# A change to a kernel

A Trainium2 kernel in Tile. Each change is traced through the code before it is run; then its result is given, and at the end why.

## The inputs

From the reference program:

~~~python
D_MODEL = 1024
BATCH = 1
SEQ = 1024
DEPTH = 1
GRID_W = 64
MEM_LEN = 256
ML_HEADS = 4
ML_WIDTH = D_MODEL // 2
ML_DIM = ML_WIDTH // ML_HEADS
ML_CHUNK = 128
NA_HEADS = 8
NA_WIDTH = D_MODEL - ML_WIDTH
NA_DIM = NA_WIDTH // NA_HEADS
NA_ROWS = 8
NA_COLS = 16
XA_HEADS = 4
XA_DIM = D_MODEL // XA_HEADS
D_FF = 128 * ((8 * D_MODEL // 3 + 127) // 128)
IN_COLS = 4 * ML_WIDTH + 4 * ML_HEADS + 3 * NA_WIDTH
DN_ALPHA = (2.0 * DEPTH) ** 0.25
DN_BETA = (8.0 * DEPTH) ** -0.25
LN_EPS = 1e-5
kernel_name = "hybrid_mlstm_natten_encoder"
_drawn_inputs = setup_inputs
def setup_inputs(seed: int = 0) -> dict:
    key = jax.random.key(seed)
    ks = jax.random.split(key, 28)
    L = DEPTH
    nrm = lambda k, shape: jax.random.normal(k, shape, jnp.float32)
    fb = jnp.linspace(3.0, 6.0, ML_HEADS, dtype=jnp.float32)
    f_fwd = 4 * ML_WIDTH + ML_HEADS
    f_bwd = 4 * ML_WIDTH + 3 * ML_HEADS
    b_in = 0.02 * nrm(ks[5], (L, IN_COLS))
    b_in = b_in.at[:, f_fwd:f_fwd + ML_HEADS].add(fb).at[:, f_bwd:f_bwd + ML_HEADS].add(fb)
    return {
        'x': nrm(ks[0], (BATCH, SEQ, D_MODEL)),
        'mem': nrm(ks[1], (BATCH, MEM_LEN, D_MODEL)),
        'ln_in_w': 1.0 + 0.02 * nrm(ks[2], (D_MODEL,)),
        'ln_in_b': 0.02 * nrm(ks[3], (D_MODEL,)),
        'w_in': nrm(ks[4], (L, D_MODEL, IN_COLS)) * D_MODEL ** -0.5,
        'b_in': b_in,
        'ml_norm_w': 1.0 + 0.02 * nrm(ks[6], (L, ML_WIDTH)),
        'na_rpb': 0.02 * nrm(ks[7], (L, NA_HEADS, 2 * NA_ROWS - 1, 2 * NA_COLS - 1)),
        'w_mix_out': nrm(ks[8], (L, D_MODEL, D_MODEL)) * (D_MODEL ** -0.5 * DN_BETA),
        'b_mix_out': 0.02 * nrm(ks[9], (L, D_MODEL)),
        'ln1_w': 1.0 + 0.02 * nrm(ks[10], (L, D_MODEL)),
        'ln1_b': 0.02 * nrm(ks[11], (L, D_MODEL)),
        'w_xq': nrm(ks[12], (L, D_MODEL, D_MODEL)) * D_MODEL ** -0.5,
        'w_xkv': nrm(ks[13], (L, D_MODEL, 2 * D_MODEL)) * D_MODEL ** -0.5,
        'w_xo': nrm(ks[14], (L, D_MODEL, D_MODEL)) * (D_MODEL ** -0.5 * DN_BETA),
        'b_xo': 0.02 * nrm(ks[15], (L, D_MODEL)),
        'ln2_w': 1.0 + 0.02 * nrm(ks[16], (L, D_MODEL)),
        'ln2_b': 0.02 * nrm(ks[17], (L, D_MODEL)),
        'w_up': nrm(ks[18], (L, D_MODEL, 2 * D_FF)) * D_MODEL ** -0.5,
        'b_up': 0.02 * nrm(ks[19], (L, 2 * D_FF)),
        'w_dw': nrm(ks[20], (L, 3, 2 * D_FF)) * 3.0 ** -0.5,
        'b_dw': 0.02 * nrm(ks[21], (L, 2 * D_FF)),
        'w_down': nrm(ks[22], (L, D_FF, D_MODEL)) * (D_FF ** -0.5 * DN_BETA),
        'b_down': 0.02 * nrm(ks[23], (L, D_MODEL)),
        'ln3_w': 1.0 + 0.02 * nrm(ks[24], (L, D_MODEL)),
        'ln3_b': 0.02 * nrm(ks[25], (L, D_MODEL)),
    }
def setup_inputs(seed=0):
    import zlib
    import numpy as np
    out = dict(_drawn_inputs(seed))
    spreads = {}
    factors = {'ml_norm_w': 21.518,
     'na_rpb': 171.859,
     'b_mix_out': 11.62,
     'ln1_w': 2.793,
     'ln1_b': 2.737,
     'b_xo': 3.286,
     'ln2_w': 2.724,
     'ln2_b': 2.698,
     'b_up': 6.462,
     'b_dw': 6.243,
     'b_down': 13.011,
     'ln3_w': 23.203,
     'ln3_b': 22.851}
    for name, (base, spread) in spreads.items():
        noise = np.random.default_rng([zlib.crc32(name.encode()), seed]).standard_normal(out[name].shape)
        drawn = base * np.exp(spread * noise) if base else spread * noise
        out[name] = jnp.asarray(drawn.astype(out[name].dtype))
    for name, factor in factors.items():
        out[name] = (out[name] * factor).astype(out[name].dtype)
    return out
~~~

## The kernel

This version passes the check below. Parts that the changes do not touch are left out, as marked.

~~~python
from contextlib import ExitStack, nullcontext
from functools import partial
import concourse.bass as bass
import concourse.tile as tile
from concourse import mybir
from concourse._compat import with_exitstack
F32 = mybir.dt.float32
F32R = mybir.dt.float32r
BF = mybir.dt.bfloat16
F16 = mybir.dt.float16
I32 = mybir.dt.int32
AF = mybir.ActivationFunctionType
OP = mybir.AluOpType
PSUM = bass.MemoryType.PSUM
D = 1024
SEQ = 1024
MEM = 256
NT = 8
FF = 2816
NFF = FF // 128
ALPHA = 2.0 ** 0.25
EPS = 1e-5
WP = 1088
BIG = 1e30
def mix(tc, anchor, main, total, fill, ftotal, lag, start=None):
    done = fdone = 0.0
    anchor[0] = start
    names = []
    more = True
    for cost in main:
        done += cost
        names.append(anchor[0])
        at = names[-1 - lag] if len(names) > lag else None
        while more and fdone / ftotal < done / total and at is not None:
            with tc.issue_after(at.ins):
                c = next(fill, None)
            if c is None:
                more = False
            else:
                fdone += c
    run(fill)
def run(gen):
    for _ in gen:
        pass
@with_exitstack
def encoder(ctx, tc, I, out):
    nc = tc.nc
    V, A, G, T, S = nc.vector, nc.scalar, nc.gpsimd, nc.tensor, nc.sync
    anchor = [None]
    def bcast_row(ap, n, off=0):
        return bass.AP(tensor=ap.tensor, offset=ap.offset + off, ap=[[0, 128], [1, n]])
    consts = ctx.enter_context(tc.tile_pool(name="consts", bufs=1, reuse_waits="tile"))
    vecs = ctx.enter_context(tc.tile_pool(name="vecs", bufs=1, reuse_waits="tile"))
    wp = ctx.enter_context(tc.tile_pool(name="weights", bufs=1, reuse_waits="tile"))
    xp = ctx.enter_context(tc.tile_pool(name="acts", bufs=1, reuse_waits="tile"))
# ... lines 56 to 62 stand in the diff
        key = "mem" if name == "tk" else name
        turn[key] = turn.get(key, -1) + 1
        tag = SET[name][turn[key] % len(SET[name])]
        return pp.tile([128, 512], F32, name=name, tag=tag, bufs=NB[tag])
    def tbank():
        return pp.tile([128, 512], F32, name="tp", tag="tp", bufs=2).rearrange("p (k t) -> p k t", k=4)
    def dscratch(name, shape, dt=F32):
        return dram.tile(shape, dt, name=name)
    h0_d = dscratch("h_0", [SEQ, D])
    part0_d = dscratch("part0", [SEQ, D])
    part1_d = dscratch("part1", [SEQ, D])
    h2_d = dscratch("h_2", [SEQ, D])
    mo_d = dscratch("mo", [SEQ, 512])
    nv_d = dscratch("nv", [SEQ, 512])
    nqk_d = dscratch("nqk", [8, 128, SEQ])
    kq_d = dscratch("kq", [2, 128, 8, D], F16)
    vo_d = dscratch("vo", [2, 128, 8, D], F16)
    mrow_d = dscratch("mrow", [64, 128])
    irow_d = dscratch("irow", [64, 128])
    ident = consts.tile([128, 128], F32, name="ident")
    G.memset(ident, 0.0)
    G.affine_select(ident, ident, pattern=[[-1, 128]], compare_op=OP.not_equal, fill=1.0, base=0,
                    channel_multiplier=1)
    mhalf = consts.tile([128, 4], F32, name="mhalf")
    V.memset(mhalf, -0.5)
    bcol = consts.tile([128, 16], F32, name="bcol")
    S.dma_start(bcol, I["b_col"])
    def vec(i, name):
        t = vecs.tile([128, D], F32, name=f"vec{i}", tag=f"vec{i}")
        S.dma_start(t, bcast_row(I[name], D))
        return t
    def wload(src, a, b, eng=None, raw=None):
        n = a * b
        if raw is None:
            raw = wp.tile([128, WP], F32, name="wraw", tag="wraw", bufs=2)
        hi = wp.tile([128, 1024], F32R, name="whi", tag="whi", bufs=5)
        lo = wp.tile([128, 1024], F32R, name="wlo", tag="wlo", bufs=5)
        r3 = raw[:, :n]
        S.dma_start(r3, src)
        A.activation(hi[:, :n], r3, AF.Copy)
        (eng or G).tensor_tensor(lo[:, :n], r3, hi[:, :n].bitcast(F32), OP.subtract)
        return (hi[:, :n].rearrange("p (a b) -> p a b", a=a), lo[:, :n].rearrange("p (a b) -> p a b", a=a))
    def wload16(src, a, b, s, pool=False, raw=None):
        if raw is None:
            raw = wp.tile([128, WP], F32, name="wraw", tag="wraw", bufs=2)[:, :a * b]
        hi, lo = (wp.tile([128, a * b], F16, name=t, tag=t, bufs=5) for t in ("whi", "wlo"))
        S.dma_start(raw, src)
        if pool:
            A.activation(hi, raw, AF.Copy, scale=s)
            G.tensor_scalar(raw, raw, s, None, op0=OP.mult)
            G.tensor_tensor(lo, raw, hi, OP.subtract)
# ... lines 114 to 135 left out
    def pow2(b, e, to=None):
        p, s = to or (col(), col())
        V.tensor_scalar(b, b, 2.0 ** -20, None, op0=OP.max)
        V.tensor_scalar(p.bitcast(I32), b.bitcast(I32), 0x7F800000, None, op0=OP.bitwise_and)
        V.tensor_scalar(s.bitcast(I32), p.bitcast(I32), -1.0, float((2 * 127 + e) << 23), op0=OP.mult, op1=OP.add)
        return p, s
    def amax_all(am, b, idt):
        pb = bank("mx")[:, :128]
        T.matmul(pb, bass.AP(tensor=am.tensor, offset=am.offset, ap=[am.ap[0], [0, 128]]), idt, start=True, stop=True)
        V.tensor_reduce(b, pb, axis=mybir.AxisListType.X, op=OP.max)
    def scale_of(cols, e):
        am = col()
        V.tensor_reduce(am, cols, axis=mybir.AxisListType.X, op=OP.max)
        b = col()
        amax_all(am, b, ident)
        return pow2(b, e)
    def ln_bound(w_t, b_t):
        m = col(2)
        V.tensor_reduce(m[:, 0:1], w_t, axis=mybir.AxisListType.X, op=OP.max, apply_absolute_value=True)
        V.tensor_reduce(m[:, 1:2], b_t, axis=mybir.AxisListType.X, op=OP.max, apply_absolute_value=True)
# ... lines 156 to 158 left out
    def split16(hi, lo, src, s):
        A.activation(hi, src, AF.Copy, scale=s)
        return V.scalar_tensor_tensor(lo, src, s, hi, op0=OP.mult, op1=OP.subtract)
    def survey_gen(pool, src, tag):
        for ap, i in src:
            t = pool.tile(list(ap.shape), F32, name="sv", tag=tag)
            S.dma_start(t, ap)
            V.tensor_reduce(sums[:, i:i + 1], t if len(ap.shape) == 2 else t.rearrange("p a c -> p (a c)"),
                            axis=mybir.AxisListType.X, op=OP.max, apply_absolute_value=True)
# ... lines 168 to 171 left out
    def half_view(s):
        return tuple(t.rearrange("p (k t) -> p k t", k=8) for t in s)
    def mm3(ps, lh, ll, rh, rl, first, last, skip=False):
        T.matmul(ps, lh, rh, start=first, stop=False, skip_group_check=skip)
        T.matmul(ps, lh, rl, start=False, stop=False, skip_group_check=skip)
        return T.matmul(ps, ll, rh, start=False, stop=last, skip_group_check=skip)
    def split(hi, lo, src):
        A.activation(hi, src, AF.Copy)
        V.tensor_tensor(lo, src, hi.bitcast(F32), OP.subtract)
    def ln_tile(r, w_t, b_t, small, late=False, hold=None, eps=EPS, parts=1, pieces=2):
        st = small.tile([128, pieces, 6], F32, name="lnst", tag=f"lnst{pieces}", bufs=3 if pieces == 2 else 1)
        with (tc.issue_after(hold.ins) if hold is not None else nullcontext()):
            for i in range(pieces):
                V.bn_stats(st[:, i, :], r[:, i * D // pieces:(i + 1) * D // pieces])
        mv = small.tile([128, 2], F32, name="lnmv", bufs=3)
        V.bn_aggr(mv, st)
# ... lines 188 to 190 left out
        if late and w_t is None:
            return V.tensor_scalar(r, r, mv[:, 0:1], rs[:, 0:1], op0=OP.subtract, op1=OP.mult)
        if late:
            for i in range(parts):
                c = slice(i * D // parts, (i + 1) * D // parts)
                V.scalar_tensor_tensor(r[:, c], r[:, c], mv[:, 0:1], w_t[:, c], op0=OP.subtract, op1=OP.mult)
# ... lines 197 to 199 left out
        A.activation(r, r, AF.Identity, scale=rs[:, 0:1], bias=rs[:, 1:2])
        if w_t is None:
# ... lines 202 to 205 left out
    def to_T(h, dst, tt):
        dh, dl = dst[tt // 4]
        o = (tt % 4) * 128
        for q in range(2):
            pt = tbank()
            for k in range(4):
                T.transpose(pt[:, k, :], h[:, (4 * q + k) * 128:(4 * q + k + 1) * 128], ident)
            split(dh[:, 4 * q:4 * q + 4, o:o + 128], dl[:, 4 * q:4 * q + 4, o:o + 128], pt)
    def to_T16(h, dst, tt, s):
        hi, lo = dst[tt // 4]
        o = (tt % 4) * 128
        for q in range(2):
            pt = tbank()
            for k in range(4):
                T.transpose(pt[:, k, :], h[:, (4 * q + k) * 128:(4 * q + k + 1) * 128], ident)
            split16(hi[:, 4 * q:4 * q + 4, o:o + 128], lo[:, 4 * q:4 * q + 4, o:o + 128], pt, s)
    with ExitStack() as ca:
        yml = None
        with ExitStack() as cm:
# ... lines 225 to 232 left out
            Bp = [xp.tile([128, 4096], F32, name="B" + "eo"[a], tag="X2" + "hl"[a]).bitcast(F16).rearrange(
                "p (n q k t) -> p n q k t", n=2, q=2, k=4) for a in range(2)]
            Aop = {f"B{q + 1}{a + 1}": (Bp[a][:, 0, q], Bp[a][:, 1, q]) for a in range(2) for q in range(2)}
            def tok(k, tt):
                o = slice(tt // 2 * 128, tt // 2 * 128 + 128)
                return tuple(Bp[tt % 2][:, n, k // 4, k % 4, o] for n in range(2))
            def bound_of(raws, junk):
                l1 = smallA.tile([128, 2], F32, name="l1", tag="l1", bufs=3)
                for i, r in enumerate(raws):
                    A.activation(junk[i], r, AF.Abs, accum_out=l1[:, i:i + 1])
# ... lines 243 to 245 left out
            def scale_by(l1, f=1.0):
                b = smallA.tile([128, 4], F32, name="us", tag="us", bufs=6)
                amax_all(l1, b[:, 0:1], ident)
# ... lines 249 to 251 left out
            def chunk_gen(src, n, out, raw=None):
                if raw is None:
                    raw = [wp.tile([128, WP], F32, name="wraw", tag="wraw", bufs=2)[:, :4 * n] for i in range(2)]
                for i in range(2):
                    S.dma_start(raw[i], src[i])
                yield
                if n > 256:
                    h, l = ([wp.tile([128, 4 * n], F16, name=t_, tag=t_, bufs=5) for i in range(2)]
                            for t_ in ("whi", "wlo"))
                else:
                    h, l = ([t_[:, :1024], t_[:, 1024:]] for t_ in (wp.tile([128, 2048], F16, name=n_, tag=n_, bufs=5)
                                                                    for n_ in ("whi", "wlo")))
# ... lines 264 to 268 left out
                out.append(([tuple(t_.rearrange("p (k c) -> p k c", k=4) for t_ in (h[i], l[i])) for i in range(2)], c))
# ... lines 270 to 280 left out
            def gate_gen():
# ... lines 282 to 290 left out
                A.activation(tmp, tmp, AF.Exp, scale=-1.0)
                V.tensor_scalar(tmp, tmp, 1.0, None, op0=OP.add)
                A.activation(tmp, tmp, AF.Ln)
                V.tensor_tensor(lf, lf, tmp, OP.subtract)
                yield
                pc = bank("s")
                T.matmul(pc[:, 0:32], triU, lf[:, 0:32], start=True, stop=True)
                T.matmul(pc[:, 32:64], triL, lf[:, 32:64], start=True, stop=True)
# ... lines 299 to 312 left out
                for s in (1, 2, 4, 8, 16, 32, 64):
                    a_, b_ = cx[cur], cx[1 - cur]
# ... lines 315 to 322 left out
                pr = bank("s")
# ... lines 324 to 364 left out
            cu = {}
            def cu_prep(u, home=None):
                if u > 3:
                    return
                raw = [wp.tile([128, WP], F32, name="wraw", tag="wraw", bufs=2)[:, :1024] for i in range(2)]
# ... lines 370 to 381 left out
                if home is not None:
                    t_ = home()
                    S1, S2, S3, S4 = (t_[:, i] for i in range(4))
                else:
                    S1, S2 = (mw.tile([128, 512], F32, name="ev2", tag="ev2", bufs=2) for i in range(2))
# ... lines 387 to 405 left out
            def cu_take(u, ps, row, a, add):
                f = 2 * (u % 2) + row
                i = f + (4 if u < 2 else 0)
                for hf in range(2):
                    dst = qk[hf][1 if u < 2 else 0][:, f].rearrange("p (j a t) -> p a j t", a=2, t=128)[:, a]
                    src = ps.rearrange("p (j t) -> p j t", t=128)[:, 2 * hf:2 * hf + 2]
# ... lines 412 to 415 left out
            def units_gen(first):
# ... lines 417 to 419 left out
                for u in range(4):
                    next(nxt, None)
                    X, Z, W = bank("cu"), bank("cu"), bank("cu")
# ... lines 423 to 449 left out
            with ExitStack() as c2:
                mm = c2.enter_context(tc.tile_pool(name="mem", bufs=1, reuse_waits="tile"))
                mT = [mm.tile([128, 8, 256], F32R, name="memT" + n, tag="memT" + n) for n in "hl"]
                raw = mm.tile([128, 8, 256], F32, name="memraw", tag="xv")
                xk = mm.tile([128, 8, 256], F32, name="xk", tag="xk")
# ... lines 455 to 460 left out
                with ExitStack() as c1:
# ... lines 462 to 497 left out
                    def norm_b(tt):
# ... lines 499 to 502 left out
                        for q in range(2):
                            pt = tbank()
# ... lines 505 to 558 left out
                    xv = None
# ... lines 560 to 580 left out
                    xv = mm.tile([128, 8, 256], F32, name="xvr", tag="xv")
# ... lines 582 to 606 left out
                T24, T13 = (xp.tile([128, 4096], F32, name="T" + x_, tag=x_).bitcast(F16).rearrange(
                    "p (n k t) -> p n k t", n=4, k=4) for x_ in ("X1h", "X1l"))
# ... lines 609 to 643 left out
                def kv_gen():
# ... lines 645 to 649 left out
                    for n in range(8):
# ... lines 651 to 654 left out
                        st = mm.tile([128, 4096], F16, name="stage", tag="memT" + "hl"[n % 2]).rearrange(
                            "p (n x) -> p n x", n=2)
                        xh, xl = pairs["xk" if n < 4 else "xv"]
# ... lines 658 to 726 left out
            mw = cm.enter_context(tc.tile_pool(name="mw", bufs=1, reuse_waits="tile"))
# ... lines 728 to 734 left out
            def k_weighted(c, d):
                pt = tbank()
                for h in range(4):
                    T.transpose(pt[:, h, :], kc(c)[:, h, :], ident)
                kw = mw.tile([128, 4, 128], F32, name="kw", tag="kw", bufs=2)
                for h in range(4):
                    k = d * 32 + c * 4 + h
                    A.activation(kw[:, h, :], pt[:, h, :], AF.Copy, scale=ekw[:, k:k + 1])
                return kw
            def state(c, d, kw, prev, new, name):
                for hp in range(2):
                    ps = bank(name)[:, :258].rearrange("p (h e) -> p h e", h=2)
                    for i in range(2):
                        anchor[0] = T.matmul(ps[:, i, :], kw[:, 2 * hp + i, :], Vc(c)[:, 2 * hp + i, :], start=True,
                                             stop=True)
                    for i in range(2):
                        h = 2 * hp + i
                        k = d * 32 + c * 4 + h
                        if prev is None:
# ... lines 754 to 761 left out
            def back_gen():
                for i in range(3):
                    cbt.append(vecs.tile([128, D], F32, name=f"vec{i}", tag=f"vec{i}"))
                cbt.append(mw.tile([128, 903], F32, name="cb3"))
                for c in range(7, 0, -1):
                    kw = k_weighted(c, 1)
                    yield
                    state(c, 1, kw, partial(Cb, c) if c < 7 else None, partial(Cb, c - 1), "stb")
                    yield
            pre = {}
            def prep(c):
                cs = slice(c * 128, (c + 1) * 128)
                mo = mw.tile([128, 512], F32, name="mo", tag="mo", bufs=2)
                Ev, Qv = (wp.tile([128, 1024], F32R, name=t_, tag=t_, bufs=5).bitcast(F32)[:, :1024].rearrange(
                    "p (d h t) -> p d h t", d=2, h=4) for t_ in ("whi", "wlo"))
                Es, Qs = [], []
                for d in range(2):
                    k0 = d * 32 + c * 4
                    E = Ev[:, d]
                    S.dma_start(E, bcast_row(mrow_d, 512, k0 * 128).rearrange("p (h t) -> p h t", h=4))
                    for h in range(4):
                        A.activation(E[:, h, :], E[:, h, :], AF.Exp, scale=-1.0,
                                     bias=g_sb[:, k0 + h:k0 + h + 1])
# ... lines 785 to 789 left out
                    if (d == 0 and c > 0) or (d == 1 and c < 7):
                        q2 = Qv[:, d]
                        S.dma_start(q2, bcast_row(irow_d, 512, k0 * 128).rearrange("p (h t) -> p h t", h=4))
# ... lines 793 to 796 left out
            def gram(c):
                pg_ = bank("G").rearrange("p (h t) -> p h t", h=4)
                for h in range(4):
                    T.matmul(pg_[:, h, :], kc(c)[:, h, :], qc(c)[:, h, :], start=True, stop=True)
# ... lines 801 to 803 left out
            wc, cb = {}, {}
            def col_load(n):
                if n < 8:
                    raw = wp.tile([128, WP], F32, name="wraw", tag="wraw", bufs=2)[:, :1024]
                    h, l = (wp.tile([128, 1024], F16, name=t_, tag=t_, bufs=5) for t_ in ("whi", "wlo"))
                    S.dma_start(raw, I["w_col"][corder[n]].rearrange("p k c -> p (k c)"))
                    cb[n] = raw, h, l, bound_of([raw], [h.bitcast(BF)])
            def col_split(n):
                if n < 8:
                    raw, h, l, l1 = cb.pop(n)
                    s, c = scale_by(l1, -0.125 if corder[n] < 4 else 1.0)
                    split16(h, l, raw, s)
                    wc[corder[n]] = tuple(t_.rearrange("p (k c) -> p k c", k=8) for t_ in (h, l)) + (c,)
            def col_gen(todo):
# ... lines 818 to 820 left out
                for i, a in todo:
                    n = corder.index(i)
                    wh, wl, c = wc[i]
                    ps = bank("cl")
                    for k in range(8):
                        mm3(ps, wh[:, k, :], wl[:, k, :], Bp[a][:, 0, k // 4, k % 4], Bp[a][:, 1, k // 4, k % 4],
# ... lines 827 to 833 left out
                    S.dma_start(nqk_d[i].rearrange("p (j a t) -> p a j t", a=2, t=128)[:, a],
# ... lines 835 to 837 left out
            for n, _ in enumerate(units_gen(cu0)):
# ... lines 839 to 843 left out
            yml = tuple(t.rearrange("p (k t) -> p k t", k=4) for t in slot("X1"))
            def ml_gen():
                Cf = None
                kw = k_weighted(0, 0)
                for c in range(NT):
                    cs = slice(c * 128, (c + 1) * 128)
# ... lines 850 to 854 left out
                    for d in range(2):
                        k0 = d * 32 + c * 4
                        Cs = Cf if d == 0 else partial(Cb, c)
                        for hp in range(2):
                            ps = bank("num")[:, :258].rearrange("p (h e) -> p h e", h=2)
                            for i in range(2):
                                h = 2 * hp + i
                                T.matmul(ps[:, i, :], Es[d][:, h, :], Vc(c)[:, h, :], start=True, stop=Qs[d] is None)
                                if Qs[d] is not None:
                                    anchor[0] = T.matmul(ps[:, i, :], Qs[d][:, h, :], Cs(h), start=False,
                                                         stop=True)
                            dn = mw.tile([128, 2], F32, name="dn", bufs=4)
                            V.scalar_tensor_tensor(dn, ps[:, :, 128], -1.0, dmin[:, k0 + 2 * hp:k0 + 2 * hp + 2],
                                                   op0=OP.mult, op1=OP.max)
                            V.tensor_tensor(dn, ps[:, :, 128], dn, OP.max)
                            V.reciprocal(dn, dn)
                            for i in range(2):
                                h = 2 * hp + i
                                if d == 0:
                                    A.activation(hm[:, h, :], ps[:, i, :128], AF.Copy, scale=dn[:, i:i + 1])
# ... lines 875 to 878 left out
                    if c < 7:
                        Ct = mw.tile([128, 4, 129], F32, name="Cf", tag="Cf", bufs=2)
                        Cn = partial(lambda t_, h: t_[:, h, :], Ct)
                        state(c, 0, kw, Cf, Cn, "st")
# ... lines 883 to 886 left out
                    st = mw.tile([128, 4, 6], F32, name="hst", bufs=2)
                    mv = mw.tile([128, 4, 2], F32, name="hmv", bufs=2)
                    for h in range(4):
                        V.bn_stats(st[:, h, :], hm[:, h, :])
                    for h in range(4):
                        V.bn_aggr(mv[:, h, :], st[:, h, :])
# ... lines 893 to 895 left out
                    nb = mw.tile([128, 4], F32, name="hnb", bufs=2)
                    V.scalar_tensor_tensor(nb, mv[:, :, 0], -1.0, rs, op0=OP.mult, op1=OP.mult)
                    for h in range(4):
                        A.activation(hm[:, h, :], hm[:, h, :], AF.Identity, scale=rs[:, h:h + 1], bias=nb[:, h:h + 1])
                    V.tensor_tensor(hm, hm, mo.rearrange("p (h t) -> p h t", h=4), OP.mult)
                    pt = tbank()
                    for h in range(4):
                        T.transpose(pt[:, h, :], hm[:, h, :], ident)
                    split(yml[0][:, :, cs], yml[1][:, :, cs], pt)
# ... lines 905 to 907 left out
            mix(tc, anchor, ml_gen(), 48.3, cg, 12, 3)
        def out_w(wname, k0, engs=(None,) * 4, raws=(None,) * 4):
            return [wload(I[wname][(k0 + k) * 128:(k0 + k + 1) * 128, :], 1, 1024, engs[k], raws[k])
                    for k in range(4)]
        def out_half(w, y, res, dst, work, name, after=None, bias=None, rbufs=3, early=False, alpha=ALPHA, todo=range(NT), home=None):
            rs = {}
            def load_r(tt):
                if tt == 0 and early:
                    rs[tt] = wp.tile([128, WP], F32, name="wraw", tag="wraw", bufs=2)[:, :D]
                elif home is not None:
# ... lines 918 to 921 left out
            load_r(todo[0])
            yield 0
            for n, tt in enumerate(todo):
                if n + 1 < NT:
                    load_r(todo[n + 1])
                r = rs.pop(tt)
                for ch in range(2):
                    ps = bank(name)
                    for k in range(4):
                        yh, yl = y(k, tt)
                        wh, wl = w[k]
                        cc = slice(ch * 512, ch * 512 + 512)
                        mm3(ps, yh, yl, wh[:, 0, cc], wl[:, 0, cc], k == 0, k == 3)
                    rc = r[:, ch * 512:ch * 512 + 512]
                    if bias is not None:
                        V.scalar_tensor_tensor(rc, rc, alpha, ps, op0=OP.mult, op1=OP.add)
                    else:
                        V.tensor_tensor(rc, ps, rc, OP.add)
                    yield 1
                if bias is not None:
                    G.tensor_tensor(r, r, bias, OP.add)
                if dst is not None:
                    S.dma_start(dst[tt * 128:(tt + 1) * 128, :], r)
                if after is not None:
                    yield from after(tt, r)
        wA = out_w("w_mix_out", 0, (None, V, None, V))
        yna = tuple(t.rearrange("p (k t) -> p k t", k=4) for t in slot("X2"))
        with ExitStack() as cn:
            nw = cn.enter_context(tc.tile_pool(name="nw", bufs=1, reuse_waits="tile"))
            masks = vecs.tile([128, D], F32, name="vec0", tag="vec0").bitcast(BF)[:, :1920]
            G.dma_start(masks, I["na_mask"])
            mo_ = {}
            o = 0
            for ct in range(3):
                for R in (8, 12):
# ... lines 957 to 981 stand in the diff
                for b in range(4):
                    s0, g0, g1 = BG[b]
                    for h in range(2):
                        hs = slice(h * 64, h * 64 + 64)
                        anchor[0] = T.matmul(po[hs, g0:g1, hs], vt[:, b, hs], PT[:, s0:s0 + g1 - g0, hs], start=b == 0,
                                             stop=b == 3, skip_group_check=True)
                    yield 1
                for h in range(2):
                    hs = slice(h * 64, h * 64 + 64)
                    src = po[hs, :, hs].rearrange("p g (r c) -> p g r c", c=16)
# ... lines 992 to 1065 stand in the diff
                yield 0
                run(late)
            def ylk(y):
                return lambda k, tt: (y[0][:, k, tt * 128:(tt + 1) * 128], y[1][:, k, tt * 128:(tt + 1) * 128])
            wB = []
            bmo = nw.tile([128, D], F32, name="bmo")
            def out_a():
                yield from out_half(wA, ylk(yml), h0_d, part0_d, nw,
                                    "fill", bias=bmo, rbufs=2, early=True)
                with tc.issue_after(vload[0].ins):
                    wB.extend(out_w("w_mix_out", 4, (V, None, V, None)))
            oa = out_a()
            S.dma_start(bmo, bcast_row(I["b_mix_out"], D))
            for _ in range(5):
                next(oa)
            mix(tc, anchor, na_gen(), 64.0, oa, 15.0, 1)
    with ExitStack() as cb_:
        yp = cb_.enter_context(tc.tile_pool(name="yp", bufs=1, reuse_waits="tile"))
        small = cb_.enter_context(tc.tile_pool(name="smallB", bufs=1, reuse_waits="tile"))
        f16 = lambda t: t.bitcast(F16)
        def evict_wb(q, dst, src, wb, i):
            w, b = wb[:, i:i + 1], wb[:, 8 + i:9 + i]
            if q == 0 or i < 6:
                A.activation(dst, src, AF.Identity, scale=w, bias=b)
            else:
                V.tensor_scalar(dst, src, w, b, op0=OP.mult, op1=OP.add)
        Kq = [yp.tile([128, 8192], F16, name=f"kq{n}", tag=t).rearrange("p (k c) -> p k c", k=8)
              for n, t in enumerate(("Yh", "Yl"))]
        for n in range(2):
            for q in range(2):
                S.dma_start(Kq[n][:, 4 * q:4 * q + 4], kq_d[n, :, 4 * q:4 * q + 4])
        inx = col(3)
        V.tensor_scalar(inx[:, 0:1], scales["o"][1], sv_, 2.0 ** -9, op0=OP.mult, op1=OP.mult)
        V.tensor_scalar(inx[:, 1:2], inx[:, 0:1], ALPHA, None, op0=OP.mult)
        V.tensor_scalar(inx[:, 2:3], inx[:, 0:1], inx[:, 0:1], EPS, op0=OP.mult, op1=OP.mult)
# ... lines 1101 to 1104 left out
        ck = cC.enter_context(tc.tile_pool(name="wkC", bufs=1, reuse_waits="tile"))
        def to_hT(ck, n, r):
            hT[n] = ck.tile([128, 2, 8, 128], F16, name="h1T", tag="h1T", bufs=2)
            hl = ck.tile([128, 2, D], F16, name="h1s", tag="h1s", bufs=2)
            split16(hl[:, 0], hl[:, 1], r, s1)
            for i in range(2):
                S.dma_start_transpose(hT[n][:, i], hl[:, i])
        rtx = ExitStack()
        rt = rtx.enter_context(tc.tile_pool(name="rtiles", bufs=1, side="right", reuse_waits="tile"))
        def home(tt):
            n = todo.index(tt)
            rs[n] = rt.tile([128, D], F32, name=f"r{n}")
            return rs[n]
        with ExitStack() as cB:
# ... lines 1119 to 1126 left out
            S.dma_start(wb2, I["ln2_c"])
            bup = small.tile([128, 2 * NFF], F32, name="bup")
            S.dma_start(bup, I["b_up"])
            m2 = col(3)
            V.tensor_reduce(m2[:, 0:1], wb2[:, 0:8], axis=mybir.AxisListType.X, op=OP.max, apply_absolute_value=True)
            V.tensor_reduce(m2[:, 1:2], wb2[:, 8:16], axis=mybir.AxisListType.X, op=OP.max, apply_absolute_value=True)
# ... lines 1133 to 1149 left out
        def sum_homes():
            T24, T13 = (f16(xp.tile([128, 4096], F32, name="T" + t, tag=t)).rearrange("p (n k t) -> p n k t", n=4, k=4)
# ... lines 1152 to 1154 left out
        def to_B(r, tt):
            o = slice(tt // 2 * 128, tt // 2 * 128 + 128)
            pts = []
            for q in range(2):
                pt = tbank()
                for k in range(4):
                    T.transpose(pt[:, k, :], r[:, (4 * q + k) * 128:(4 * q + k + 1) * 128], ident)
                pts.append(pt)
            B1 = B1s[:, tt // 2]
            spare = lambda i: vecs.tile([128, D], F32, name=f"spare{i}", tag=f"vec{i}")
            if tt % 2:
                if tt == todo[-1]:
                    r = spare(1)
                dst = [r[:, i * 512:i * 512 + 512].rearrange("p (k t) -> p k t", k=4) for i in range(2)]
            else:
                dst = [B1[:, q] for q in range(2)]
            for q in range(2):
                for k in range(4):
                    i = 4 * q + k
                    evict_wb(q, dst[q][:, k], pts[q][:, k], wb2, i)
            if tt % 2 == 0:
                for q in range(2):
                    A.activation(Bh[:, 0, q, :, o], B1[:, q], AF.Copy)
                    V.tensor_tensor(Bh[:, 1, q, :, o], B1[:, q], Bh[:, 0, q, :, o], OP.subtract)
# ... lines 1179 to 1181 left out
            e12, e22 = dst
            t12, t34 = ((spare(2 * i) if tt == todo[-1] else
                         wp.tile([128, WP], F32, name="wraw", tag="wraw", bufs=2)[:, :1024]).rearrange(
                "p (i k t) -> p i k t", i=2, k=4) for i in range(2))
            T1, T2, T3, T4 = t12[:, 0], t12[:, 1], t34[:, 0], t34[:, 1]
            def pair(n, src):
                h, l = (t[:, :, o] for t in Bop[n])
                A.activation(h, src, AF.Copy)
                (G if n in ("B22", "T3") else V).tensor_tensor(l, src, h, OP.subtract)
            V.tensor_tensor(T1, e12, B1[:, 0], OP.subtract)
            V.tensor_tensor(T2, e22, T1, OP.subtract)
            pair("T2", T2)
            pair("T1", T1)
            V.tensor_tensor(T3, e22, e12, OP.subtract)
            pair("B22", e22)
            pair("T3", T3)
            V.tensor_tensor(T4, B1[:, 1], T2, OP.subtract)
            pair("T4", T4)
        Vo = [[], []]
        for i in range(4):
            for n in range(2):
                v_ = wp.tile([128, 2048], F16, name=("whi", "wlo")[n], tag=("whi", "wlo")[n], bufs=5).rearrange(
# ... lines 1204 to 1206 left out
        Bop["B22"] = tuple(wp.tile([128, 2048], F16, name=t, tag=t, bufs=5).rearrange("p (k t) -> p k t", k=4)
                           for t in ("whi", "wlo"))
        def scores(ck, n):
            t = hT.pop(n)
            P = ck.tile([128, D], F32, name="P", tag="P", bufs=1)
            hl = ck.tile([128, 2, D], F16, name="Ps", tag="Ps", bufs=2)
            mn = small.tile([128, 8], F32, name="mn", bufs=3)
            for ch in range(2):
                ps = bank("S2")
                for k in range(8):
                    c = slice(ch * 512, ch * 512 + 512)
                    mm3(ps, t[:, 0, k], t[:, 1, k], Kq[0][:, k, c], Kq[1][:, k, c], k == 0, k == 7)
                m = mn[:, 2 * ch:2 * ch + 2]
                V.tensor_reduce(m, ps.rearrange("p (h m) -> p h m", h=2), axis=mybir.AxisListType.X, op=OP.max)
                V.tensor_scalar(m, m, ncs, None, op0=OP.mult)
                for h in range(2 * ch, 2 * ch + 2):
                    o = h % 2 * 256
                    A.activation(P[:, h * 256:h * 256 + 256], ps[:, o:o + 256], AF.Exp, scale=cs_, bias=mn[:, h:h + 1],
                                 accum_out=mn[:, 4 + h:5 + h])
                l = mn[:, 4 + 2 * ch:6 + 2 * ch]
                V.reciprocal(l, l)
                V.tensor_scalar(l, l, 2.0 ** 14, None, op0=OP.mult)
                for h in range(2 * ch, 2 * ch + 2):
                    o = slice(h * 256, h * 256 + 256)
                    split16(hl[:, 0, o], hl[:, 1, o], P[:, o], mn[:, 4 + h:5 + h])
            return hl
        early = f16(xp.tile([128, 4096], F32, name="PTe", tag="X1h")).rearrange("p (i c) -> p i c", i=4)
        def to_PT(hl, n):
            i = 2 if n == NT - 1 else n % 2
            t = (early[:, n] if n < 2 else f16(vecs.tile([128, D], F32, name=f"vec{i}", tag=f"vec{i}"))).rearrange(
                "p (n k t) -> p n k t", n=2, k=8)
            for i in range(2):
                S.dma_start_transpose(t[:, i], hl[:, i])
            probs[n] = t
        def out_d(n, lag=1):
            r, t, tt = rs.pop(n), probs.pop(n), todo[n]
            for ch in range(2):
                ps = bank("S2")
                c = slice(ch * 512, ch * 512 + 512)
                for k in range(8):
                    mm3(ps, t[:, 0, k], t[:, 1, k], Vo[0][k][:, c], Vo[1][k][:, c], k == 0, k == 7)
                V.scalar_tensor_tensor(r[:, c], r[:, c], alx, ps, op0=OP.mult, op1=OP.add)
                yield
            holds.append(ln_tile(r, None, None, small, hold=holds[-1] if holds else None, late=n == NT - 1, eps=epx))
# ... lines 1251 to 1258 left out
        P = scores(ck, 0)
        for n in range(NT - 1):
            Pn = scores(ck, n + 1)
            to_PT(P, n)
            P = Pn
# ... lines 1264 to 1268 left out
        to_PT(P, NT - 1)
# ... lines 1270 to 1272 left out
        def in_wp():
            h, l = ([wp.tile([128, 2048], F16, name=n, tag=n, bufs=5) for i in range(2)] for n in ("whi", "wlo"))
# ... lines 1275 to 1278 left out
        def in_ur():
            t = ur.tile([128, 3072], F16, name="unitA")
            h, l = (wp.tile([128, 2048], F16, name=n, tag=n, bufs=5) for n in ("whi", "wlo"))
            return t[:, :1536], h, t[:, 1536:], l, t[:, :2048]
        class Units:
            def __init__(self):
                self.raw, self.got, self.am, self.s = {}, {}, {}, {}
            def load(self, v):
                if v < NFF:
                    self.raw[v] = ur.tile([128, 2048], F32, name="ur", tag="ur", bufs=2)
                    return S.dma_start(self.raw[v], I["w_up"][v])
            def bound(self, v):
                if v < NFF:
                    self.am[v] = ur.tile([128, 1], BF, name="am", tag="am", bufs=3)
                    l1 = ur.tile([128, 1], F32, name="l1", tag="l1", bufs=3)
                    A.activation(self.home(v)[4].bitcast(BF), self.raw[v], AF.Abs, accum_out=l1)
                    V.tensor_copy(self.am[v], l1)
            def scale(self, v):
# ... lines 1297 to 1307 left out
            def prep(self, v, early=False):
# ... lines 1309 to 1322 left out
                s12, s34 = (wp.tile([128, WP], F32, name="wraw", tag="wraw", bufs=2)[:, :1024] for i in range(2))
                S1, S2, S3, S4 = s12[:, :512], s12[:, 512:], s34[:, :512], s34[:, 512:]
# ... lines 1325 to 1371 left out
        with rtx:
            X, Z, W = {}, {}, {}
# ... lines 1374 to 1384 left out
        with ExitStack() as cE:
# ... lines 1386 to 1396 left out
            def post(v):
# ... lines 1398 to 1405 left out
                cg, cu = cs
# ... lines 1407 to 1465 left out
                    raw = wp.tile([128, WP], F32, name="wraw", tag="wraw", bufs=2)[:, :1024]
# ... lines 1467 to 1481 left out
            for v in range(NFF):
                loaded = units.load(v + 3) or loaded
                pr = units.prep(v + 2)
# ... lines 1485 to 1550 left out
        with ExitStack() as cF:
# ... lines 1552 to 1592 left out
                    rs[tt] = (wp.tile([128, WP], F32, name="wraw", tag="wraw", bufs=2)[:, :D] if tt % 2 else
                              wk.tile([128, D], F32, name="r", tag="r", bufs=2))
# ... lines 1595 to 1597 left out
            for tt in range(NT):
# ... lines 1599 to 1602 left out
                r0, r1 = r[:, :512], r[:, 512:]
                V.tensor_tensor(r0, r0, half0[:, tt], OP.add)
                last = tt == NT - 1
# ... lines 1606 to 1618 left out
def layout(inputs):
# ... lines 1620 to 1644 left out
    ct = np.r_[0:1024, 2064:3088]
# ... lines 1646 to 1663 left out
    st = rpb.strides
    wide = np.lib.stride_tricks.as_strided(rpb[:, 3:, 15:], shape=(8, 4, 16, 12, 48),
# ... lines 1666 to 1673 left out
        for R in (8, 12):
# ... lines 1675 to 1693 left out
~~~

## The check

Each version is built for the chip and then run in the instruction-level simulator with its race detector on. The run must end, and the outputs must be finite and agree with the reference within bounds. A version can fail by a data race, a semaphore race, a deadlock, NaN or inf, wrong values, a read of memory that it has not written, or a refusal by the build. The simulator fills memory that was never written with NaN and refuses most reads of bytes that still belong to an earlier tile. Tile gives a tile its slot at its first write; tiles of one tag take their slots in the order in which the code first writes them, while other ready work may be reordered; a deadlock over slots is found when the kernel is built.

## Change 1, to the kernel above

~~~diff
--- before.py
+++ after.py
@@ -56,7 +56,7 @@
     dram = ctx.enter_context(tc.tile_pool(name="scratch", bufs=1, space=bass.MemoryType.DRAM))
     pp = ctx.enter_context(tc.tile_pool(name="psum", bufs=1, space=PSUM))
     NB = {"X": 2, "Y": 3, "Z": 1, "tp": 2}
-    SET = dict(tk="XXYYYZ", cl="X", xk="X", xv="X", st="X", stb="Y", s="Y", mem="XXYYYZ", cu="XXYYYZ", G="Z", num="Y", o="X", S="Y", xq="X", pv="X", S2="XXYYYZ",
+    SET = dict(tk="XXYYYZ", cl="X", xk="X", xv="X", st="X", stb="Y", s="Y", mem="XXYYYZ", cu="XXYYYZ", G="Z", num="Y", o="X", S="YYYX", xq="X", pv="X", S2="XXYYYZ",
                fill="Z", out="XXYYYZ", z="XXYYYZ", mx=["tp"], dn=["tp", "tp", "X", "X", "Y", "Y", "Y", "Z"])
     turn = {}
     def bank(name):
@@ -957,25 +957,16 @@
                     mo_[ct, R] = masks[:, o:o + R * 32].rearrange("p (r c) -> p r c", c=32)
                     o += R * 32
             tabs = {}
-            def tab_tiles(ct):
-                for rt, R in ((0, 8), (1, 12), (3, 8)):
-                    tabs[ct, rt] = nw.tile([128, R, 32], F32, name=f"tb{ct}_{rt}")
-            def q_tiles(i):
-                return tuple(nw.tile([128, 4, 128], F32R, name=f"qs{n}{i}") for n in "hl")
-            tab_tiles(0)
-            qs = [q_tiles(0)]
-            tab_tiles(1)
-            wide1 = nw.tile([128, 12, 48], F32, name="wide")
-            tab_tiles(2)
-            qs += [q_tiles(1), q_tiles(2)]
-            for n_, w_, b_ in (("qr", 1024, 2), ("kr", 1024, 2), ("kh", 512, 2), ("kl", 512, 2), ("r", 1024, 2)):
-                nw.tile([128, w_], F32, name=n_, tag=n_, bufs=b_)
-            for (a_, b_), e_ in zip(qs, (V, G, G)):
-                e_.memset(a_.bitcast(F32), 0.0)
-                e_.memset(b_.bitcast(F32), 0.0)
+            for ct in range(3):
+                for g, R in ((0, 8), (1, 12), (2, 12), (3, 8)):
+                    tabs[ct, g] = nw.tile([128, R, 32], F32, name=f"tb{ct}_{g}")
+            wide1 = nw.tile([128, 2, 576], F32, name="wide")
+            for n_, b_ in (("qr", 2), ("kr", 2), ("qp", 2), ("r", 2)):
+                nw.tile([128, 1024], F32, name=n_, tag=n_, bufs=b_)
             CB = [0, 8, 24, 32]
             vload = [None]
             GSLOT = (0, 1, 4, 7)
+            GK = ((0, 8), (0, 12), (4, 12), (8, 8))
             BG = ((0, 0, 2), (2, 0, 3), (5, 1, 4), (8, 2, 4))
             def pv_gen(p, cb, vt, PT):
                 po = bank("o").rearrange("p (g t) -> p g t", g=4)
@@ -992,74 +983,76 @@
                     oh, ol = (y[hs, p, :].rearrange("p (g r c) -> p g r c", r=4, c=64)
                               [:, :, :, cb * 16:cb * 16 + 16] for y in yna)
                     split(oh, ol, src)
+            def scores(banks, pair, q, k, cb):
+                for g, ps in zip(pair, banks):
+                    r0, R = GK[g]
+                    for h in range(2):
+                        hs, ho = (slice(i * 64, i * 64 + 64) for i in (h, h ^ (g // 2)))
+                        anchor[0] = T.matmul(ps[ho, :R * 32], q[hs, cb, g], k[hs, r0:r0 + R, CB[cb]:CB[cb] + 32],
+                                             start=True, stop=True, skip_group_check=True)
             def na_gen():
                 late = None
-                n = 0
                 for p in range(4):
                     if p % 2:
                         wide = wide1
                     else:
-                        wide = vecs.tile([128, D], F32, name="vec1", tag="vec1")[:, :576].rearrange(
-                            "p (r c) -> p r c", r=12)
-                    S.dma_start(wide, I["na_wide"][p])
+                        wide = nw.tile([128, 2, 576], F32, name="wide0", tag="wide0")
+                    S.dma_start(wide[:, 0], I["na_wide"][p].rearrange("p r c -> p (r c)"))
+                    for h in range(2):
+                        S.dma_start(wide[64 - h * 64:128 - h * 64, 1],
+                                    I["na_wide"][p, h * 64:h * 64 + 64].rearrange("p r c -> p (r c)"))
+                    wides = [wide[:, i].rearrange("p (r c) -> p r c", r=12) for i in range(2)]
                     if p == 0:
-                        qr = vecs.tile([128, D], F32, name="vec2", tag="vec2").rearrange("p (r c) -> p r c", c=64)
-                        kr = wp.tile([128, WP], F32, name="wraw", tag="wraw", bufs=2)[:, :D].rearrange(
-                            "p (r c) -> p r c", c=64)
+                        qr = vecs.tile([128, D], F32, name="vec2", tag="vec2")
+                        kr = vecs.tile([128, D], F32, name="vec1", tag="vec1")
                     else:
-                        qr = nw.tile([128, 16, 64], F32, name="qr", tag="qr", bufs=2)
-                        kr = nw.tile([128, 16, 64], F32, name="kr", tag="kr", bufs=2)
-                    S.dma_start(qr, nqk_d[p].rearrange("p (r c) -> p r c", c=64))
-                    S.dma_start(kr, nqk_d[4 + p].rearrange("p (r c) -> p r c", c=64))
+                        qr, kr = (nw.tile([128, 1024], F32, name=n_, tag=n_, bufs=2) for n_ in ("qr", "kr"))
+                    S.dma_start(qr, nqk_d[p])
+                    S.dma_start(kr, nqk_d[4 + p])
+                    qp = nw.tile([128, 1024], F32, name="qp", tag="qp", bufs=2)
+                    A.activation(qp.rearrange("p (b r c) -> p r b c", b=4, c=16),
+                                 qr.rearrange("p (r b c) -> p r b c", b=4, c=16), AF.Copy)
+                    q, k = qp.rearrange("p (b g t) -> p b g t", b=4, g=4), kr.rearrange("p (r c) -> p r c", c=64)
                     for cb in range(4):
                         ct = (0, 1, 1, 2)[cb]
                         k0 = CB[cb]
                         if cb != 2:
-                            for rt, R, dk0 in ((0, 8, 4), (1, 12, 0), (3, 8, 0)):
-                                tb = tabs[ct, rt]
-                                x0 = (16, 8, 0)[ct]
-                                G.tensor_tensor(tb, mo_[ct, R], wide[:, dk0:dk0 + R, x0:x0 + 32], OP.subtract)
-                        qh, ql = qs[n % 3]
-                        n += 1
-                        for h in range(2):
-                            hs = slice(h * 64, h * 64 + 64)
-                            src = qr[hs, :, cb * 16:cb * 16 + 16].rearrange("p (g r) c -> p g r c", r=4)
-                            oh = qh[hs, :, h * 64:h * 64 + 64].rearrange("p g (r c) -> p g r c", c=16)
-                            ol = ql[hs, :, h * 64:h * 64 + 64].rearrange("p g (r c) -> p g r c", c=16)
-                            A.activation(oh, src, AF.Copy)
-                            (V if n < 2 else G).tensor_tensor(ol, src, oh.bitcast(F32), OP.subtract)
-                        kh = nw.tile([128, 16, 32], F32R, name="kh", tag="kh", bufs=2)
-                        kl = nw.tile([128, 16, 32], F32R, name="kl", tag="kl", bufs=2)
-                        A.activation(kh, kr[:, :, k0:k0 + 32], AF.Copy)
-                        (V if n < 2 else G).tensor_tensor(kl, kr[:, :, k0:k0 + 32], kh.bitcast(F32), OP.subtract)
+                            x0 = (16, 8, 0)[ct]
+                            for g, R, dk0 in ((0, 8, 4), (1, 12, 0), (2, 12, 0), (3, 8, 0)):
+                                G.tensor_tensor(tabs[ct, g], mo_[ct, R], wides[g // 2][:, dk0:dk0 + R, x0:x0 + 32],
+                                                OP.subtract)
                         vt = nw.tile([128, 4, 128], F32, name="vt", tag="vt", bufs=3)
                         for g in range(4):
                             vload[0] = S.dma_start(vt[:, g, :],
                                         bass.AP(tensor=nv_d.tensor, offset=nv_d.offset + (g * 256 + k0) * 512 + p * 128,
                                                 ap=[[64 * 512, 4], [512, 32], [1, 128]]))
                         PT = nw.tile([128, 10, 128], F32, name="PT", tag="PT", bufs=2)
-                        for g in range(4):
-                            r0, R, rt = ((0, 8, 0), (0, 12, 1), (4, 12, 1), (8, 8, 3))[g]
-                            nk = R * 32
-                            ps = bank("S")[:, :nk]
-                            mm3(ps, qh[:, g, :], ql[:, g, :], kh[:, r0:r0 + R, :].rearrange("p r c -> p (r c)"),
-                                kl[:, r0:r0 + R, :].rearrange("p r c -> p (r c)"), True, True)
-                            P = nw.tile([128, 384], F32, name="P", tag="P", bufs=5)
-                            mn = nw.tile([128, 2], F32, name="mn", bufs=6)
-                            V.tensor_tensor_reduce(P[:, :nk], ps, tabs[ct, rt].rearrange("p r c -> p (r c)"), 1.0, BIG,
-                                                   OP.add, OP.min, mn[:, 0:1])
-                            A.activation(P[:, :nk], P[:, :nk], AF.Exp, scale=-1.0, bias=mn[:, 0:1],
-                                         accum_out=mn[:, 1:2])
-                            V.reciprocal(mn[:, 1:2], mn[:, 1:2])
-                            V.tensor_scalar(P[:, :nk], P[:, :nk], mn[:, 1:2], None, op0=OP.mult)
-                            yield 1
-                            nb = R // 4
-                            pt = tbank()
-                            for b in range(nb):
-                                T.transpose(pt[:, b, :], P[:, b * 128:(b + 1) * 128], ident)
-                            A.activation(PT[:, GSLOT[g]:GSLOT[g] + 2 * nb - 1:2], pt[:, :nb, :], AF.Copy)
-                            if late is not None:
-                                next(late)
+                        for pair in ((0, 3), (1, 2)):
+                            banks = [bank("S") for g in pair]
+                            scores(banks, pair, q, k, cb)
+                            for g, ps in zip(pair, banks):
+                                nk = GK[g][1] * 32
+                                nb = nk // 128
+                                P = nw.tile([128, 384], F32, name="P", tag="P", bufs=5)
+                                mn = nw.tile([128, 2], F32, name="mn", bufs=6)
+                                V.tensor_tensor_reduce(P[:, :nk], ps[:, :nk], tabs[ct, g].rearrange("p r c -> p (r c)"),
+                                                       1.0, BIG, OP.add, OP.min, mn[:, 0:1])
+                                A.activation(P[:, :nk], P[:, :nk], AF.Exp, scale=-1.0, bias=mn[:, 0:1],
+                                             accum_out=mn[:, 1:2])
+                                V.reciprocal(mn[:, 1:2], mn[:, 1:2])
+                                V.tensor_scalar(P[:, :nk], P[:, :nk], mn[:, 1:2], None, op0=OP.mult)
+                                yield 1
+                                pt = tbank()
+                                for b in range(nb):
+                                    T.transpose(pt[:, b, :], P[:, b * 128:(b + 1) * 128], ident)
+                                dst = PT[:, GSLOT[g]:GSLOT[g] + 2 * nb - 1:2].rearrange("p b (h q) -> p b h q", h=2)
+                                if g // 2:
+                                    (pr, bs, hs_, qs_) = dst.ap
+                                    dst = bass.AP(tensor=dst.tensor, offset=dst.offset + 64,
+                                                  ap=[pr, bs, [-hs_[0], 2], qs_])
+                                A.activation(dst, pt[:, :nb, :].rearrange("p b (h q) -> p b h q", h=2), AF.Copy)
+                                if late is not None:
+                                    next(late)
                         if late is not None:
                             run(late)
                         late = pv_gen(p, cb, vt, PT)
~~~

### Trace

1. The hunks, in order.
 - `SET`: `S="Y"` becomes `S="YYYX"`, so the rotation of score banks now includes tag X (2 banks), beside Y (3).
 - The tiles of pool `nw`: four tables per `ct` instead of three; no `qs`, `kh`, `kl` or their memsets; `wide` becomes `[128, 2, 576]`; tag `qp` is added, as is the constant `GK`.
 - New function `scores`: fp32 matmuls on 64 partitions by 64 columns, four per pair.
 - `na_gen`, loads: `wide0`, a swapped copy of `wide`, `kr` moved from `wraw` to `vec1`, and `qp`.
 - `na_gen`, tables: group 2 gets its own, and groups 2 and 3 use `wides[1]`.
 - `na_gen`, softmax: pairs `(0, 3)` and `(1, 2)`, with a hand-built negative-step `dst` into `PT`.

2. Banks. X2 + Y3 + Z1 + tp2 = 8, unchanged. `turn["S"]` starts at 0 and each `cb` makes four calls: g0 Y, g3 Y, g1 Y, g2 X. The last `cb` has the same pattern, since 4 divides evenly. Could X, which also serves `bank("o")`, form a cycle? In a middle trip the first `next(late)` of `cb` writes `po` of `cb-1` into X. Then the second pair writes its X bank. The remaining `next(late)` and `run(late)` finish `po` and its `split`. The S bank is released by the `tensor_tensor_reduce`, which reads only its own matmuls and table and, as first write of a new `P` and `mn`, needs a slot that only earlier `P` and `mn` tiles can hold. With two X slots, at most one older `po` and one S are live, and neither waits on a later one. During the first `cb`, `late` is None. No cycle appears.

3. Space in `nw`, per partition. Tables go from 28·32·4·3 = 10752 to 40·32·4·3 = 15360 (+4608). `qs` frees 12288. `wide` +2304, `wide0` +4608, `qp` +8192, `kh`/`kl` −8192. The net is −768 bytes, so there is no growth.

4. Loads. `wide[:, 0]` takes 12·48 = 576 elements on 128 partitions. For h=0 partitions 64..127 of `wide[:, 1]` take source rows 0..63; for h=1 partitions 0..63 take rows 64..127. All of `wides[1]` is therefore written before it is read. `wide0` is used for p=0 and p=2; p=2 waits for the release after p=0's last table. `wide1` is one tile rewritten at p=3, which Tile orders after its p=1 readers.

5. `kr` on `vec1` at p=0. That slot was taken at p=0 by the old `wide`, so the earlier holder (`cbt`) has to end in either version. p=2 no longer claims it. `wraw` loses one claimant, so the rotation shared with `load_r(0)` and the later `wload` calls only gets shorter. No new wait runs backwards.

6. `qp`. The output view is `p r b c` over `(b r c)` and the input view `p r b c` over `(r b c)`: both [128, 16, 4, 16]. Element (r, b, c) lands at b·256 + r·16 + c. With `(b g t)`, block cb=2, g=3 begins at 512+192 = 704, which is row 12 of block 2. Each `q[hs, cb, g]` is 64 contiguous columns, 4 rows by 16. The old `src` had the same order. All 1024 elements are written.

7. Matmuls. The lhsT is 64×64 and the rhs is `k[hs, r0:r0+R, CB[cb]:CB[cb]+32]`. For g=3 that is rows 8..15, 256 columns; for g=2 rows 4..15, 384; for cb=3 columns 32..63. All lie inside 16×64 and under 512 fp32. Both operands start on the same partition, 0 or 64. Outputs start at 0 or 64, and `ho` for g=2, 3 is the opposite half. The old zero-padded query contributed nothing across heads, so a 64-deep contraction computes the same score. Full fp32 replaces the three-term split without loss.

8. Is a PSUM collision possible? Within g=0, h=0 comes from row tile 0 to partitions 0..63 and h=1 from row tile 64 to 64..127, in one bank. The Trainium skill's PSUM page quotes AWS that different row tiles must not access one bank at the same time, and TensorE queue order does not separate row tiles. The same page's measured collision is two row tiles into one bank × quadrant. Here quadrants {0,1} and {2,3} are disjoint. For g=3 the halves swap, again disjoint and in another bank. So no bank × quadrant receives two row tiles from one score tile. The quoted AWS wording remains broader, so this is a residual risk rather than a demonstrated conflict.

9. `start=True` twice in one bank: does the second clear the first? The PSUM page limits the cleared zero region to the quadrants written, which are disjoint, and each group is a single matmul. `V.tensor_tensor_reduce` reads `ps[:, :nk]` after both halves are written, so no partition is unwritten.

10. Tables. Groups 2 and 3 hold head 1 on partitions 0..63, matching `wides[1]`. `dk0` is 4, 0, 0, 0 for g=0, 1, 2, 3, as before (old g=2 used rt 1 with dk0 0). The mask `mo_[ct, R]` must be equal on both halves; its construction is in lines left out, but it has no head index and is shared by groups. cb=2 reuses ct=1's four tables, built at cb=1. Rewriting at the next p waits for earlier readers. `G` reads SBUF only.

11. Transpose and eviction. P's partition becomes the column of `pt`, so for g=2, 3 columns 0..63 are head 1. `dst` begins at +64 with step −64 and count 2: h index 0 goes to 64..127, h index 1 to 0..63. That restores head order for `PT[:, ..., hs]` in `pv_gen`. Slots: g=0 {0,2}, g=1 {1,3,5}, g=2 {4,6,8}, g=3 {7,9}; ten slots, each written once. Is the unpacking of `dst.ap` into four sound? Partition, block, half and query make four entries. The negative step stays inside the 128 columns. The Trainium skill's SBUF page reports backward steps measured for reads; for such a write it gives no measurement. The access enters through `A.activation` on a tile's tensor, in the manner of the hand-built view in `amax_all`.

12. Order of use. All four groups of a `cb` are evicted before `late = pv_gen(p, cb, vt, PT)`, so the changed group order cannot expose an unwritten `PT` slot. `PT` has 2 buffers; the one two trips old was drained by `run(late)`. `P` bufs=5 and `mn` bufs=6 have the same use per `cb`.

13. Names. A second `def scores(ck, n)` exists in `encoder`, but `na_gen` is run by `mix` before that definition executes. `q`, `k`, `pr` and `qs_` are local to `na_gen`. The removed `n` has no remaining reader there.

14. Weighing. No value, space or slot fault is found. The riskiest new access is the pair of score matmuls from two row tiles into one bank, closed by `ho` putting them in different quadrants; the next is the reversed `dst`. The forecast is a pass, with the PSUM sharing as the main alternative.

Verdict before the run: it passes the check (chance of passing: 69 in 100).

### Result

The version passed the check. It also gave the right result on a Trainium2 chip.

## Why change 1 passed

A near version was refused by the build:

~~~text
AssertionError: matmul: the stationary operand (lhsT) lowers to [[1024, 64], [64, 4], [1, 16]], which must be a [K, M] pattern with exactly one free dimension (got 3 dims including the partition dim); slice or rearrange lhsT so its free dims merge (the compiler back end: "RHS AP can only have one free dimension")
  line 1083, in encoder: mix(tc, anchor, na_gen(), 64.0, oa, 15.0, 1)
  line 30, in mix: for cost in main:
  line 1040, in na_gen: scores(ps[:, :R * 32], int(rt == 1), q[:, 4 * g:4 * g + 4], k, cb, r0, R, i == 0, i == 2)
  line 991, in scores: anchor[0] = T.matmul(ps[ho], q[hs, :, cb * 16:cb * 16 + 16],
~~~

From that version to this one (the hunks that bear on the fault; 2 others are left out):

~~~diff
--- before.py
+++ after.py
@@ -986,44 +984,41 @@
                               [:, :, :, cb * 16:cb * 16 + 16] for y in yna)
                     split(oh, ol, src)
-            def scores(ps, swap, q, k, cb, r0, R, first, last):
-                for h in range(2):
-                    hs, ho = slice(h * 64, h * 64 + 64), slice((h ^ swap) * 64, (h ^ swap) * 64 + 64)
-                    anchor[0] = T.matmul(ps[ho], q[hs, :, cb * 16:cb * 16 + 16],
-                                         k[hs, r0:r0 + R, CB[cb]:CB[cb] + 32], start=first, stop=last,
-                                         skip_group_check=True)
+            def scores(banks, pair, q, k, cb):
+                for g, ps in zip(pair, banks):
+                    r0, R = GK[g]
+                    for h in range(2):
+                        hs, ho = (slice(i * 64, i * 64 + 64) for i in (h, h ^ (g // 2)))
+                        anchor[0] = T.matmul(ps[ho, :R * 32], q[hs, cb, g], k[hs, r0:r0 + R, CB[cb]:CB[cb] + 32],
+                                             start=True, stop=True, skip_group_check=True)
             def na_gen():
                 late = None
                 for p in range(4):
                     if p % 2:
-                        wide, wides = wide1, wides1
+                        wide = wide1
                     else:
-                        v1 = vecs.tile([128, D], F32, name="vec1", tag="vec1")
-                        wide = v1[:, :576].rearrange("p (r c) -> p r c", r=12)
-                        wides = nw.tile([128, 12, 48], F32, name="wides0", tag="wides0")
-                    S.dma_start(wide, I["na_wide"][p])
+                        wide = nw.tile([128, 2, 576], F32, name="wide0", tag="wide0")
+                    S.dma_start(wide[:, 0], I["na_wide"][p].rearrange("p r c -> p (r c)"))
                     for h in range(2):
-                        S.dma_start(wides[64 - h * 64:128 - h * 64], I["na_wide"][p, h * 64:h * 64 + 64])
+                        S.dma_start(wide[64 - h * 64:128 - h * 64, 1],
+                                    I["na_wide"][p, h * 64:h * 64 + 64].rearrange("p r c -> p (r c)"))
+                    wides = [wide[:, i].rearrange("p (r c) -> p r c", r=12) for i in range(2)]
                     if p == 0:
-                        qr = vecs.tile([128, D], F32, name="vec2", tag="vec2").rearrange("p (r c) -> p r c", c=64)
-                        kr = wp.tile([128, WP], F32, name="wraw", tag="wraw", bufs=2)[:, :D].rearrange(
-                            "p (r c) -> p r c", c=64)
+                        qr = vecs.tile([128, D], F32, name="vec2", tag="vec2")
+                        kr = vecs.tile([128, D], F32, name="vec1", tag="vec1")
                     else:
-                        qr = nw.tile([128, 16, 64], F32, name="qr", tag="qr", bufs=2)
-                        kr = nw.tile([128, 16, 64], F32, name="kr", tag="kr", bufs=2)
-                    S.dma_start(qr, nqk_d[p].rearrange("p (r c) -> p r c", c=64))
-                    S.dma_start(kr, nqk_d[4 + p].rearrange("p (r c) -> p r c", c=64))
-                    qh, kh = (nw.tile([128, 16, 64], F32R, name=n_, tag=n_, bufs=2) for n_ in ("qh", "kh"))
-                    ql, kl = qr.bitcast(F32R), kr.bitcast(F32R)
-                    for x, xh, xl in ((qr, qh, ql), (kr, kh, kl)):
-                        A.activation(xh, x, AF.Copy)
-                        (G if p else V).tensor_tensor(xl, x, xh.bitcast(F32), OP.subtract)
+                        qr, kr = (nw.tile([128, 1024], F32, name=n_, tag=n_, bufs=2) for n_ in ("qr", "kr"))
+                    S.dma_start(qr, nqk_d[p])
+                    S.dma_start(kr, nqk_d[4 + p])
+                    qp = nw.tile([128, 1024], F32, name="qp", tag="qp", bufs=2)
+                    A.activation(qp.rearrange("p (b r c) -> p r b c", b=4, c=16),
+                                 qr.rearrange("p (r b c) -> p r b c", b=4, c=16), AF.Copy)
+                    q, k = qp.rearrange("p (b g t) -> p b g t", b=4, g=4), kr.rearrange("p (r c) -> p r c", c=64)
                     for cb in range(4):
                         ct = (0, 1, 1, 2)[cb]
                         k0 = CB[cb]
                         if cb != 2:
-                            for rt, R, dk0 in ((0, 8, 4), (1, 12, 0), (3, 8, 0)):
-                                tb = tabs[ct, rt]
-                                x0 = (16, 8, 0)[ct]
-                                G.tensor_tensor(tb, mo_[ct, R], (wides if rt == 1 else wide)[:, dk0:dk0 + R, x0:x0 + 32],
+                            x0 = (16, 8, 0)[ct]
+                            for g, R, dk0 in ((0, 8, 4), (1, 12, 0), (2, 12, 0), (3, 8, 0)):
+                                G.tensor_tensor(tabs[ct, g], mo_[ct, R], wides[g // 2][:, dk0:dk0 + R, x0:x0 + 32],
                                                 OP.subtract)
                         vt = nw.tile([128, 4, 128], F32, name="vt", tag="vt", bufs=3)
@@ -1033,16 +1028,13 @@
                                                 ap=[[64 * 512, 4], [512, 32], [1, 128]]))
                         PT = nw.tile([128, 10, 128], F32, name="PT", tag="PT", bufs=2)
-                        for pair in ((0, 1), (3, 2)):
+                        for pair in ((0, 3), (1, 2)):
                             banks = [bank("S") for g in pair]
-                            for i, (q, k) in enumerate(((qh, kh), (qh, kl), (ql, kh))):
-                                for g, ps in zip(pair, banks):
-                                    r0, R, rt = GK[g]
-                                    scores(ps[:, :R * 32], int(rt == 1), q[:, 4 * g:4 * g + 4], k, cb, r0, R, i == 0, i == 2)
+                            scores(banks, pair, q, k, cb)
                             for g, ps in zip(pair, banks):
-                                r0, R, rt = GK[g]
-                                nk = R * 32
+                                nk = GK[g][1] * 32
+                                nb = nk // 128
                                 P = nw.tile([128, 384], F32, name="P", tag="P", bufs=5)
                                 mn = nw.tile([128, 2], F32, name="mn", bufs=6)
-                                V.tensor_tensor_reduce(P[:, :nk], ps[:, :nk], tabs[ct, rt].rearrange("p r c -> p (r c)"),
+                                V.tensor_tensor_reduce(P[:, :nk], ps[:, :nk], tabs[ct, g].rearrange("p r c -> p (r c)"),
                                                        1.0, BIG, OP.add, OP.min, mn[:, 0:1])
                                 A.activation(P[:, :nk], P[:, :nk], AF.Exp, scale=-1.0, bias=mn[:, 0:1],
~~~

The easiest place to break was the stationary operand. For one column block, a query group is 4 rows of 16 columns with row step 64. Sliced from the unpacked layout, that is two free dimensions.

The near version did this with `q[hs, :, cb * 16:cb * 16 + 16]`. Its message prints the pattern `[[1024, 64], [64, 4], [1, 16]]` and demands "exactly one free dimension". That rule comes from the message.

Here `A.activation(qp.rearrange("p (b r c) -> p r b c", b=4, c=16), ...)` first repacks each partition as block, row, column. `q[hs, cb, g]` then covers 64 adjacent elements starting at cb·256 + g·64, one free dimension of step 1. The moving operand `k[hs, r0:r0 + R, CB[cb]:CB[cb] + 32]` keeps two free dimensions in both versions; the message refuses only lhsT.

The other risk is two row tiles writing one bank. `ho` sends the two heads to partitions 0–63 and 64–127, so no bank and quadrant receives both. The skill's PSUM page measured the error for one bank × quadrant, but its AWS quotation advises more widely against sharing the bank. The chip run was right for this kernel.

The trace in hindsight. The forecast was right. Step 6 decided it: "64 contiguous columns" is the property the near version lacked. It was offered as proof of element order, and neither it nor step 7 tested lhsT against a one-free-dimension rule, so that risk was closed only by its fact. The space sum recounts to −768 bytes and element 704 is block 2, row 12. Step 8's doubt over two row tiles in one bank, and step 11's over the backward write step, are settled for this kernel by the correct chip run; neither becomes a general rule. Step 10's mask symmetry rested on left-out lines; the right values support it.

To carry over. When a matmul's stationary operand becomes a direct slice of a wider tile, write out its pattern and check that the free dimensions merge into one. If two row tiles of one tiling mode share a bank with no wait or explicit drain between their writes, check that their outputs lie in different quadrants.
